# A change to a kernel

A Trainium2 kernel in raw Bass. Each change is traced through the code before it is run; then its result is given, and at the end why.

## The inputs

From the reference program:

~~~python
D_MODEL = 1024
BATCH = 1
SEQ = 512
DEPTH = 1
GRID_W = 64
CTX_LEN = 256
HEAD_DIM = 64
ATT_W = D_MODEL // 2
NA_HEADS = ATT_W // HEAD_DIM
NA_ROWS_MAX = 8
NA_COLS = 16
NA_QCOLS = 16
SG_W = D_MODEL // 4
SG_GROUPS = 4
SG_CHUNK = 128
CV_W = D_MODEL // 4
CV_GROUPS = 4
CV_KERNEL = 31
MIX_W = ATT_W + SG_W + CV_W
N_IN = 3 * ATT_W + 2 * SG_W + 2 * CV_W
D_FF = 256 * ((8 * D_MODEL // 3 + 255) // 256)
FFN_KERNEL = 3
EPS = 1e-6
NEG_INF = -1e30
ATT_HEADS = 8
ATT_WIDTH = ATT_HEADS * HEAD_DIM
CONV_GROUPS = 8
CONV_WIDTH = D_MODEL - ATT_WIDTH
CONV_K = 3
FFN_CONV_K = 3
D_FF_2 = 2816
Q_BLOCK = 128
RMS_EPS = 1e-6
IN_COLS = 3 * ATT_WIDTH + 3 * CONV_WIDTH + 2 * D_MODEL
IN_SPLITS = (ATT_WIDTH, 2 * ATT_WIDTH, 3 * ATT_WIDTH,
             3 * ATT_WIDTH + CONV_WIDTH, 3 * ATT_WIDTH + 2 * CONV_WIDTH,
             3 * ATT_WIDTH + 3 * CONV_WIDTH, 3 * ATT_WIDTH + 3 * CONV_WIDTH + D_MODEL)
_drawn_inputs = setup_inputs
def setup_inputs(seed=0):
    out = dict(first_inputs(seed))
    for name, value in second_inputs(seed + 1).items():
        if name != "x":
            out[name + "_2"] = value
    return out
def setup_inputs(seed=0):
    import zlib
    import numpy as np
    out = dict(_drawn_inputs(seed))
    spreads = {}
    factors = {'norm1_g': 2.992,
     'na_rpb': 4.91,
     'sg_norm_g': 6.116,
     'sg_norm_b': 8.0,
     'sg_b': 3.152,
     'cv_b': 8.0,
     'cv_norm_g': 18.297,
     'cv_norm_b': 40.027,
     'ffn_conv_b': 21.477,
     'norm2_g': 6.006}
    for name, (base, spread) in spreads.items():
        noise = np.random.default_rng([zlib.crc32(name.encode()), seed]).standard_normal(out[name].shape)
        drawn = base * np.exp(spread * noise) if base else spread * noise
        out[name] = __import__('jax').numpy.asarray(drawn.astype(out[name].dtype))
    for name, factor in factors.items():
        out[name] = (out[name] * factor).astype(out[name].dtype)
    return out
~~~

## The kernel

This version passes the check below. Parts that the changes do not touch are left out, as marked.

~~~python
from contextlib import ExitStack
import numpy as np
import concourse.bass as bass
from concourse import mybir
from concourse.alu_op_type import AluOpType as ALU
F32 = mybir.dt.float32
F32R = mybir.dt.float32r
ACT = mybir.ActivationFunctionType
AX = mybir.AxisListType
P = 128
D = 1024
KC = D // P
T = 512
TT = T // P
# ... lines 15 to 18 left out
ATT = HEADS * HD
AC = ATT // P
# ... lines 21 to 26 left out
DFF = 2816
FC = DFF // P
# ... lines 29 to 36 left out
SCALE = HD ** -0.5
EPS = 1e-6
# ... lines 39 to 61 left out
    CONSTS[_name] = (_at, _n)
    _at += _n
N_CONSTS = _at
KEPT = 3
LATE_KEPT = 6
UP_HALVES = 5
# ... lines 68 to 73 stand in the diff
UP_TURN = 5
EARLY_SLOTS = (0, 1, 2, 3, 4, 5, 0, 1, 2, 3, 0, 1)
ADA_TILES = 8
EARLY_ROWS = KC
ROWS_BEFORE_NORM2 = 3 * KC
# ... lines 79 to 81 left out
class Loads:
    def __init__(self, io):
        self.io, self.load, self.tile_load, self.where, self.first, self.n_rows = io, [], [], [], {}, EARLY_ROWS
# ... lines 85 to 92 left out
    def block(self, group, name, o):
        w = self.io[name]
        at = 0
        for n in split_sizes(w.shape[2]):
            self.tile(group, w[o, :, at:at + n, :], n * P, at, n)
            at += n
    def wide(self, group, name, t):
        w = self.io[name]
        self.tile(group, w[t, :, :, :], w.shape[2] * w.shape[3], t * w.shape[2], w.shape[2])
def load_order(io):
# ... lines 103 to 115 left out
    l.tile("last", io["w_out_last"][:, :], OUT_SPLIT * P, 0, OUT_SPLIT)
# ... lines 117 to 132 left out
    for kind, *of in BETWEEN:
        if kind == "conv":
            l.block("between", "w_conv3", 3 * of[0] + of[1])
        else:
            l.block("between", "w_gates2", of[0])
    for o in range(KC):
        l.block("merge", "w_gates2", KC + o)
        l.block("merge", "w_att2", o)
        l.block("merge", "w_convb2", o)
    for o in range(KC):
        l.block("out2", "w_out2", o)
# ... lines 144 to 151 stand in the diff
    fill, turn = [], [0]
    def bank():
        turn[0] += 1
        return NORM_BANKS[(turn[0] - 1) % 2]
    def other(b):
        return NORM_BANKS[1 - NORM_BANKS.index(b)]
    def block(group, kind="product", chunks=KC):
        b = bank()
        return [(1.0, (kind, group, first[group], j, b, j == chunks - 1)) for j in range(chunks)]
# ... lines 161 to 186 left out
    total, done, order, at = sum(w for w, _ in fill), 0.0, [step for _, step in first_of_all], 0
# ... lines 188 to 219 left out
    order, at = [("between", 0)], 1
# ... lines 221 to 232 left out
def two_blocks(nc, io, out):
    with ExitStack() as whole:
        def sb(stack, name, shape, dt=F32):
            return stack.enter_context(nc.sbuf_tensor(name, shape, dt))
        def semaphore(name):
            return whole.enter_context(nc.semaphore(name))
        x = sb(whole, "x_res", [P, KC, T])
        h_hi = sb(whole, "h_hi", [P, KC, T], F32R)
        h_lo = sb(whole, "h_lo", [P, KC, T], F32R)
# ... lines 242 to 246 left out
        squares = sb(whole, "squares", [P, 2, T])
        normed = sb(whole, "normed", [P, 2, T])
        exact = sb(whole, "exact", [P, 2, T])
        small = sb(whole, "small", [P, TT])
        x_total = sb(whole, "x_total", [P, TT])
        both_gains = sb(whole, "both_gains", [P, KC])
        std = sb(whole, "std", [P, 2 * TT])
        rstd = sb(whole, "rstd", [P, 2 * TT])
# ... lines 255 to 258 left out
        banks = whole.enter_context(nc.psum_tensor("banks", [P, 8, T], F32))
        bank = [banks[:, b, :] for b in range(8)]
# ... lines 261 to 317 left out
                y_buf = sb(merge, "y_buf", [P, KC, T])
                products = sb(merge, "products", [P, 4, T])
        with ExitStack() as between_stages:
            late_hi = sb(between_stages, "late_hi", [P, LATE_KEPT, SLOT], F32R)
            late_lo = sb(between_stages, "late_lo", [P, LATE_KEPT, SLOT], F32R)
# ... lines 323 to 329 stand in the diff
        def cols_of(name):
            at, n = COLUMNS[name]
            return cols[:, at:at + n]
        def const(name):
            at, n = CONSTS[name]
# ... lines 335 to 349 left out
            return a.rearrange("p (g r c) -> p r g c", r=ROWS, c=GROUP)
        def rows_of(a):
            return a.rearrange("p (r g c) -> p r g c", r=ROWS, c=GROUP)
        low, high = slice(0, P // 2), slice(P // 2, P)
        loads = load_order(io)
# ... lines 355 to 361 stand in the diff
                at = 0 if n == KC else n - 2 if n < KC else n - KC - 3
                return (late_hi[:, at, :], late_lo[:, at, :]), W["out2"] - 1 if n <= KC else t - KC - 1
            at = (W["out2"] + (n - KC - 1 if n < KC + 4 else n - KC - 6)) % KEPT
            return (w_hi[:, at, :], w_lo[:, at, :]), t - KC - 1 if n < KC + 4 else t - 5 if n < KC + 9 else t - KEPT
        row_load = [i for i, entry in enumerate(loads.load) if entry[0] == "row"]
        MIXER, STEPS = mixer_order(W), stick_order()
        s_c, s_cols, s_consts, s_crow, s_xc, s_sg_small, s_vmid, s_out = (
            semaphore(f"in_{n}") for n in ("c", "cols", "consts", "crow", "xc", "sg_small", "vmid", "out"))
        s_bias = [semaphore(f"in_bias{i}") for i in range(2)]
        s_early = [semaphore(f"in_early{i}") for i in range(6)]
        s_x = [semaphore(f"in_x{i}") for i in range(KC // 2)]
        s_raw = [semaphore(f"in_raw{i}") for i in range(RAW)]
        s_hi = semaphore("tile_hi")
        s_lo = semaphore("tile_ready")
        s_used = semaphore("tile_used")
        s_cleared, s_modulation, s_ada_sums, s_selected = (semaphore(n) for n in ("cleared", "ada_tile", "ada_sums", "ada_selected"))
        s_row = semaphore("ada_row")
        s_ones, s_pads, s_silu_c, s_silu_row = (semaphore(n) for n in ("ones", "pads", "silu_c", "silu_row"))
        s_own = semaphore("vector_own")
        s_own_act = semaphore("scalar_own")
        class Count:
            def __init__(self, sem, base):
                self.sem, self.base = sem, base
            def at(self, n):
                return self.sem, self.base + n
            def chunk(self, k):
                return self.base + k + 1
        NORM_COUNTS = {"square": KC, "add": KC - 2, "sum": 1, "root": 1, "factor": 1, "spread": 1}
        norm_sems = [[semaphore(f"norm{i}_{n}") for n in NORM_COUNTS] for i in range(2)]
        norm_base = [[0] * len(NORM_COUNTS) for _ in range(2)]
        class NormSems:
            def __init__(self, at, **others):
                self.square, self.add, self.sum, self.root, self.factor, self.spread = (
                    Count(*of) for of in zip(norm_sems[at], norm_base[at]))
# ... lines 396 to 403 left out
        n_final.bank = NORM_BANKS[0]
        input_sems = [semaphore(f"input_{n}") for n in ("plain", "exact", "hi", "lo")]
        class InputSems:
            def __init__(self, plain, exact, both):
                self.plain, self.exact, self.hi, self.lo = (
                    Count(sem, KC * stages) for sem, stages in zip(input_sems, (plain, exact, both, both)))
        h_one, h_two, h_three, h_four = (InputSems(*n) for n in ((0, 0, 0), (0, 1, 1), (2, 1, 3), (4, 1, 5)))
        h_ctx = InputSems(0, 0, 0)
        h_ctx.plain, h_ctx.exact, h_ctx.hi, h_ctx.lo = (Count(semaphore(f"context_{n}"), 0) for n in ("plain", "exact", "hi", "lo"))
        s_factor, s_factor_ctx, s_xn, s_mods, s_gains, s_mod = (
            semaphore(n) for n in ("factor", "factor_ctx", "x_normed", "mods", "gains", "mod"))
        s_cv_gate, s_cv_in, s_tap_v = (semaphore(n) for n in ("cv_gate", "cv_in", "tap_v"))
        s_gelu_v, s_gelu_u, s_sg_turned, s_sg_copied, s_sg_centred, s_sg_root, s_sg_ready, s_sg_mixed, s_sg_done = (
            semaphore(n) for n in ("gelu_v", "gelu_u", "sg_turned", "sg_copied", "sg_centred", "sg_root", "sg_ready",
                                   "sg_mixed", "sg_done"))
        s_k_sum, s_k, s_v_sum, s_v, s_q = (semaphore(n) for n in ("k_sum", "k", "v_sum", "v", "q"))
        s_scores, s_max, s_exp, s_recip, s_probs, s_over, s_copied, s_values = (
            semaphore(n) for n in ("scores", "max", "exp", "recip", "probs", "over", "copied", "values"))
        s_gmean, s_gsquare, s_gcentred, s_groot, s_gfactor, s_gspread, s_gnorm, s_cv_out = (
            semaphore(n) for n in ("g_mean", "g_square", "g_centred", "g_root", "g_factor", "g_spread", "g_norm", "cv_out"))
        s_att, s_mix_hi, s_mix_lo, s_x1, s_late = (semaphore(n) for n in ("att", "mix_hi", "mix_lo", "x1", "late_out"))
        s_up_centre, s_up_conv, s_up_silu, s_up_act, s_a_hi, s_a_lo = (
            semaphore(n) for n in ("up_centre", "up_conv", "up_silu", "up_act", "a_hi", "a_lo"))
        s_x1f, s_x1n, s_down_half = semaphore("x1_ffn"), semaphore("x1_normed"), Count(s_late, OUT_SPLIT + 1)
        s_out2_half = Count(s_late, OUT_SPLIT + 2)
        s_minus, s_qk2, s_v2_sum, s_v2 = (semaphore(n) for n in ("minus", "qk2", "v2_sum", "v2"))
        s_zsum, s_third, s_zabs, s_zexp, s_zln, s_spf, s_sp, s_zall, s_zexpw, s_zval, s_gate_raw = (
            semaphore(f"stick_{n}") for n in ("scores", "third", "abs", "exp", "ln", "softplus", "sp", "sums", "weights", "values", "gate"))
        s_cc, s_ccx, s_cc_centre, s_ccb, s_cnv_hi, s_cnv_lo, s_att_hi, s_att_lo = (
            semaphore(n) for n in ("cc", "ccx", "cc_centre", "ccb", "cnv_hi", "cnv_lo", "att_hi", "att_lo"))
        s_gate_a, s_gate_c, s_ga, s_gc, s_m_sum, s_m_hi, s_m_lo = (
            semaphore(n) for n in ("gate_a", "gate_c", "gated_a", "gated_c", "merged", "m_hi", "m_lo"))
        s_y, s_yn, s_x2_v = (semaphore(n) for n in ("y", "y_normed", "x2_v"))
# ... lines 437 to 446 stand in the diff
        def stick_columns(n, j, t=None):
            b, at = stick_place(n, j)
            return b, slice(at + ((j if t is None else t) - j) * P, at + (TT - j) * P)
        VALUES_BANK, BETWEEN_BANKS = STICK, NORM_BANKS
        LAST_HEADS = (AC - 1) * CBLK
        AMONG_LAST_ROUNDS = (1, 2)
        HALF = T // 2
        HALVES = [slice(0, HALF), slice(HALF, T)]
        NT = TT // 2
# ... lines 456 to 462 left out
            return 1 + 2 * half + n
        def piece(half, k):
            i = KC * half + k
            return normed[:, i // 2 % 2, HALVES[i % 2]]
        OUTPUT_UNITS = [(o, slice(0, T)) for o in range(KC - 3)] + [(o, HALVES[half]) for half in range(2) for o in range(KC - 3, KC)]
# ... lines 468 to 473 stand in the diff
            slot = EARLY_SLOTS[i]
            return early[:, slot, :, :], (s_early[slot], 16 * EARLY_SLOTS[:i + 1].count(slot))
        def tensor_program(e):
            freed = {}
            def free(b):
                if b in freed:
                    e.wait_ge(*freed[b])
# ... lines 481 to 485 left out
            def product(dst, lhs_hi, lhs_lo, rhs_hi, rhs_lo, first, last, parts=None, n=0):
                if parts is not None:
                    e.wait_ge(parts[0], n)
                with_high(dst, lhs_hi, lhs_lo, rhs_hi, first)
                if parts is not None:
                    e.wait_ge(parts[1], n)
                return with_low(dst, lhs_hi, rhs_lo, last)
            def tile_of(t):
                e.wait_ge(s_lo, t + 1)
                return kept_at(t)[0]
            def linear_steps(t, n_tiles, b, src_hi, src_lo, ready=None, need=None):
                for i in range(n_tiles):
                    k0, count, _ = loads.where[t + i]
# ... lines 499 to 508 left out
            def linear(*of, **more):
                for _ in linear_steps(*of, **more):
                    pass
            def side_by_side(t, banks, src_hi, src_lo, ready, need=None):
                parts = [tile_of(t + i) for i in range(2)]
                k0, count, _ = loads.where[t]
# ... lines 515 to 527 left out
            def half_parts(t, b, half, src_hi, src_lo, at=0, order=range(KC), ready=None, need=None, done=None):
                hi, lo = tile_of(t)
                tok = HALVES[half]
# ... lines 531 to 553 left out
            def side_by_side_halves(half, tiles, banks, ready, need, done, between):
                blocks = [half_parts(t, b, half, h_hi, h_lo, at=HALF * half, ready=ready, need=need, done=done) for t, b in zip(tiles, banks)]
# ... lines 556 to 561 left out
            def sum_over_partitions(b, part, nt, first, last):
                for t in range(nt):
                    done = e.matmul(bank[b][:, t:t + 1], part[:, t * P:(t + 1) * P], ones[:, :], start=(first and t == 0),
                                    stop=(last and t == nt - 1), skip_group_check=True)
                return done
# ... lines 567 to 573 left out
            def spread(b, f, nt):
                for t in range(nt):
                    done = e.matmul(bank[b][:, t * P:(t + 1) * P], f[:, t:t + 1].to_broadcast([P, P]), identity, start=True, stop=True)
                return done
# ... lines 578 to 607 left out
            def values_high(k, banks, src, ready):
# ... lines 609 to 617 left out
                _, lo = tile_of(t)
                for n, b in enumerate(banks):
                    e.matmul(bank[b][:, :], src[:, k, n * P:(n + 1) * P], lo[:, w], start=False, stop=False)
            def values_low(k, banks, src, ready):
                hi, _ = tile_of(W["v"] + k // 2)
# ... lines 623 to 824 left out
                hi, lo = tile_of(W["last"])
# ... lines 826 to 928 left out
            for i in range(4):
                k0, count, _ = loads.where[W["v2"] + i]
                hi, lo = tile_of(W["v2"] + i)
                for t, b in enumerate(v_banks):
                    if i == 0:
                        free(b)
                    for j in range(count):
                        k, w, tok = k0 + j, slice(j * ATT, (j + 1) * ATT), slice(t * P, (t + 1) * P)
# ... lines 937 to 949 left out
            def stick_scores(c):
# ... lines 951 to 960 left out
                for n, j in ((0, 0), (1, 0), (0, 2), (1, 1), (0, 1), (1, 3), (1, 2), (0, 3)):
                    part = (low, high)[n]
# ... lines 963 to 1034 left out
            def output_sums(half):
# ... lines 1036 to 1047 left out
                output_sum(NORM_BANKS[half], half, SCALED_SQUARES).then_inc(n_post.sum.sem, 1)
                freed[NORM_BANKS[half]] = (s_x2_total, half + 1)
            def output_spreads(half):
# ... lines 1051 to 1057 left out
                done.then_inc(n_post.spread.sem, 1)
# ... lines 1059 to 1061 left out
                for j, _ in enumerate(half_steps(W["out2"] + o, b, half, m_hi, m_lo, done=s_used if half else s_late)):
# ... lines 1063 to 1071 left out
            tiles = [W["up2"] + n for n in range(UP_HALVES)]
            side_by_side_halves(0, tiles, places, (h_four.hi.sem, h_four.lo.sem), fourth_ready, None, {1: output_sums, 5: output_spreads})
            side_by_side_halves(1, tiles, places, (h_four.hi.sem, h_four.lo.sem), fourth_ready, s_used, {})
            for half in range(2):
                freed[NORM_BANKS[half]] = h_four.plain.at(KC * (half + 1))
            for o in range(2 * FC):
                b = (turn + o) % 6
                if o >= UP_HALVES:
# ... lines 1080 to 1128 stand in the diff
                nonlocal kept
                for t in range(kept, min(upto, N_TILES)):
                    i, n = loads.tile_load[t], loads.where[t][2]
                    e.wait_ge(s_raw[i % RAW], 16 * (i // RAW + 1))
                    (hi, _), last = kept_at(t)
                    if last >= 0:
                        e.wait_ge(s_used, last + 1)
                    e.activation(hi[:, 0:n], raw[:, i % RAW, 0:n], ACT.Copy).then_inc(s_hi, 1)
                kept = max(kept, upto)
            def square(n, k, src, total, part, ring=2, scale=1.0):
                if k > ring:
                    e.wait_ge(*n.add.at(k - ring))
                e.activation(part if k else total, src, ACT.Square, scale=scale).then_inc(n.square.sem, 1)
            def root(n, nt, count=1):
                e.wait_ge(*n.sum.at(count))
                e.wait_ge(s_cols, 16)
                e.activation(std[:, n.at:n.at + nt], bank[n.bank][:, 0:nt], ACT.Sqrt, scale=1.0 / D, bias=col("eps")).then_inc(n.root.sem, 1)
            def split_hi(src, dst, done):
                e.activation(dst, src, ACT.Copy).then_inc(done, 1)
            def modulated(k):
# ... lines 1149 to 1152 left out
                e.activation(grid_of(h_hi[:, k, :]), rows_of(x_normed(k)), ACT.Identity, scale=gains[:, k, 0:1],
                             bias=mods[:, k, 0:1]).then_inc(h_one.hi.sem, 1)
                e.activation(exact[:, k % 2, :], x_normed(k), ACT.Identity, scale=gains[:, k, 0:1],
                             bias=mods[:, k, 0:1]).then_inc(h_one.exact.sem, 1)
            def context(k):
# ... lines 1158 to 1161 left out
                e.activation(hc_hi[:, k, :], xc[:, k, :], ACT.Identity, scale=gains[:, k, 1:2],
                             bias=mods[:, k, 1:2]).then_inc(h_ctx.hi.sem, 1)
                e.activation(normed[:, k % 2, 0:CTX], xc[:, k, :], ACT.Identity, scale=gains[:, k, 1:2],
                             bias=mods[:, k, 1:2]).then_inc(h_ctx.exact.sem, 1)
# ... lines 1166 to 1173 left out
            e.wait_ge(*n_one.spread.at(1))
            e.activation(factor, bank[n_one.bank][:, :], ACT.Copy).then_inc(s_factor, 1)
# ... lines 1176 to 1188 left out
            e.wait_ge(*n_ctx.spread.at(1))
            e.activation(factor_ctx, bank[n_ctx.bank][:, 0:CTX], ACT.Copy).then_inc(s_factor_ctx, 1)
# ... lines 1191 to 1226 left out
            def exponents(i):
# ... lines 1228 to 1231 left out
                for n in range(2):
                    e.activation(probs[u][:, n, :], bank[n][:, :], ACT.Exp, bias=soft[:, u, n:n + 1],
                                 accum_out=soft[:, u, 2 + n:3 + n]).then_inc(s_exp, 1)
# ... lines 1235 to 1273 left out
            def gate_copied(half, b):
                e.wait_ge(s_sg_turned, half + 1)
                for t in (2 * half, 2 * half + 1):
                    e.activation(sg_v[:, t, :], bank[b][:, t % 2 * SG:(t % 2 + 1) * SG], ACT.Copy,
                                 accum_out=sums[:, t:t + 1]).then_inc(s_sg_copied, 1)
# ... lines 1279 to 1362 left out
                             bias=col("eps")).then_inc(n_two.root.sem, 1)
# ... lines 1364 to 1454 left out
            for c in range(2 * AC):
                prepare(W["qk2"] + c + 3)
                e.wait_ge(s_used, W["qk2"] + c + 1)
                dst, scale = (q2[:, c, :], SCALE) if c < AC else (k2[:, c - AC, :], 1.0)
# ... lines 1459 to 1491 left out
            def between(i):
# ... lines 1493 to 1502 left out
                elif n[0] == 1:
# ... lines 1504 to 1506 left out
                    e.activation(exact[:, c % 2, :], normed[:, c % 2, :], ACT.Copy,
                                 scale=col("conv_mix_w_2", 3 * c + 2)).then_inc(s_cc_centre, 1)
# ... lines 1509 to 1534 left out
            def output_unit(u):
                o, tok = OUTPUT_UNITS[u]
# ... lines 1537 to 1539 left out
                e.activation((parts_of if u else totals)[Y_SQUARES][:, tok], src, ACT.Square).then_inc(n_post.square.sem, 1)
                e.activation(y_buf[:, o, tok], src, ACT.Copy, scale=col("norm_mix_post_2", o)).then_inc(s_y, 1)
                if added_before(u):
                    e.wait_ge(*n_four.add.at(added_before(u)))
                e.activation((parts_of if u else totals)[SCALED_SQUARES][:, tok], src, ACT.Square,
                             scale=col("norm_mix_post_2", o)).then_inc(n_four.square.sem, 1)
            def post_root(half):
                at = n_post.at + NT * half
                e.wait_ge(*n_post.sum.at(2 * half + 1))
                e.activation(std[:, at:at + NT], bank[(NORM_BANKS[1], (turn + KC - 1) % 6)[half]][:, 0:NT], ACT.Sqrt, scale=1.0 / D,
                             bias=col("eps")).then_inc(n_post.root.sem, 1)
            def fourth_root(half):
                at = n_four.at + NT * half
                e.wait_ge(s_x2_total, half + 1)
                e.activation(std[:, at:at + NT], small[:, NT * half:NT * half + NT], ACT.Sqrt).then_inc(n_four.root.sem, 1)
            def fourth_hi(half, k):
                e.wait_ge(*h_four.plain.at(KC * half + k + 1))
                split_hi(piece(half, k), h_hi[:, k, HALVES[half]], h_four.hi.sem)
            e.wait_ge(s_m_lo, KC)
            prepare(W["out2"] + 5)
            for o in range(KC - 3):
                prepare(W["out2"] + (7, 9, 11, 12, 13)[o])
                e.wait_ge(s_used, W["out2"] + o + 1)
# ... lines 1563 to 1569 left out
            e.wait_ge(s_used, W["out2"] + KC - 2)
            output_unit(KC)
            e.wait_ge(s_used, W["out2"] + KC - 1)
# ... lines 1573 to 1575 left out
            e.wait_ge(s_used, W["out2"] + KC)
# ... lines 1577 to 1589 left out
            for f in range(FC):
# ... lines 1591 to 1593 left out
                for n, (dst, w) in enumerate(((u, 3 * f + 2), (y, 3 * (FC + f) + 2))):
                    e.wait_ge(s_used, W["up2"] + 2 * f + n + 1)
                    if f >= 2:
                        e.wait_ge(*s_a2_lo.at(f - 1))
                    e.activation(dst, bank[b[n]][:, :], ACT.Copy, scale=col("conv_ffn_w_2", w)).then_inc(s_up2_centre.sem, 1)
                    if n == 0:
                        prepare(W["up2"] + max(2 * f + 4, 8))
                e.wait_ge(*s_up2_conv.at(2 * f + 2))
                e.activation(y, y, ACT.Gelu_apprx_tanh).then_inc(s_up2_gelu.sem, 1)
                e.wait_ge(*s_up2_act.at(f + 1))
                split_hi(u, a2_hi[:, f, :], s_a2_hi.sem)
                if 2 <= f < 4:
# ... lines 1606 to 1633 stand in the diff
                nonlocal kept
                for t in range(kept, min(upto, N_TILES)):
                    i, n, (hi, lo) = loads.tile_load[t], loads.where[t][2], kept_at(t)[0]
                    e.wait_ge(s_hi, t + 1)
                    e.tensor_tensor(lo[:, 0:n], raw[:, i % RAW, 0:n], hi[:, 0:n].bitcast(F32),
                                    ALU.subtract).then_inc(s_lo, 1)
                kept = max(kept, upto)
# ... lines 1641 to 1646 left out
            def add(n, k, total, part):
# ... lines 1648 to 1650 left out
                e.tensor_tensor(total, total, part, ALU.add).then_inc(n.add.sem, 1)
            def reciprocal_root(n, nt):
                e.wait_ge(*n.root.at(1))
                e.reciprocal(rstd[:, n.at:n.at + nt], std[:, n.at:n.at + nt]).then_inc(n.factor.sem, 1)
            def row(w):
                nonlocal rows_done
                e.wait_ge(s_silu_row, 1)
                e.tensor_tensor_reduce(out=w, in0=w, in1=silu_row[:, :], scale=1.0, scalar=0.0, op0=ALU.mult, op1=ALU.add,
                                       accum_out=mod_raw[:, rows_done:rows_done + 1]).then_inc(s_row, 1)
# ... lines 1660 to 1670 left out
            def modulation_ready(first, count):
                e.wait_ge(s_row, KC * (first + count - 2))
# ... lines 1673 to 1675 left out
            def tap(n):
                nonlocal taps
                for i in range(taps, min(taps + n, CC * TAPS)):
                    c, k = i // TAPS, i % TAPS
                    src, acc = cv_in[:, c, k:k + T], cv_acc[:, c, :]
                    if k == 0:
                        e.wait_ge(s_cv_in, c + 1)
                        e.wait_ge(s_pads, 2)
                        e.tensor_scalar(acc, src, col("cv_w", i), col("cv_b", c), ALU.mult, ALU.add).then_inc(s_tap_v, 1)
# ... lines 1685 to 2153 left out
            def cross(u):
                o, tok = OUTPUT_UNITS[u]
# ... lines 2156 to 2159 left out
            def output_add(u, what, part_sem, add_sem):
                tok = OUTPUT_UNITS[u][1]
# ... lines 2162 to 2195 left out
            def added_y(half, k):
                i, tok = KC * half + k, HALVES[half]
# ... lines 2198 to 2203 left out
                e.tensor_tensor(x[:, k, tok], x[:, k, tok], y_buf[:, k, tok], ALU.add).then_inc(s_x2_v, 1)
            def fourth_plain(half, k):
# ... lines 2206 to 2208 left out
                e.wait_ge(s_x2_v, i + 1)
                e.scalar_tensor_tensor(out=piece(half, k), in0=x[:, k, HALVES[half]], scalar=col("norm_ffn_pre_2", k),
                                       in1=bank[NORM_BANKS[half]][:, HALF:T], op0=ALU.mult, op1=ALU.mult).then_inc(h_four.plain.sem, 1)
# ... lines 2212 to 2256 left out
            for f in range(FC):
                u, y = normed[:, f % 2, :], exact[:, f % 2, :]
                for n, dst in enumerate((u, y)):
                    src, w = bank[(turn + 2 * f + n) % 6][:, :], 3 * (n * FC + f)
                    e.wait_ge(*s_up2_centre.at(2 * f + n + 1))
                    step(before(src, dst, col("conv_ffn_w_2", w), 2))
                    then()
                    before(src, dst, col("conv_ffn_w_2", w + 1), 1).then_inc(s_up2_conv.sem, 1)
                    if n == 0:
                        low(W["up2"] + 8)
                e.wait_ge(*s_up2_gelu.at(f + 1))
                e.tensor_tensor(u, u, y, ALU.mult).then_inc(s_up2_act.sem, 1)
                e.wait_ge(*s_a2_hi.at(f + 1))
# ... lines 2270 to 2300 stand in the diff
            e.wait_ge(*h_ctx.lo.at(KC))
            bias(0)
            bias(1)
            e.wait_ge(s_row, EARLY_ROWS)
            e.wait_ge(s_v, TT)
            e.dma_start(v_mid[low, :, :], v_loc[high, 0:CBLK - 1, :]).then_inc(s_vmid, 16)
            e.dma_start(v_mid[high, :, :], v_loc[low, 1:CBLK, :]).then_inc(s_vmid, 16)
            e.dma_start(sg_small[:, :], io["sg_small"]).then_inc(s_sg_small, 16)
# ... lines 2309 to 2311 left out
        def sync_program(e):
            def load(first, beyond):
                for i in range(first, beyond):
                    if i >= RAW:
                        kind, _, _, n = loads.load[i - RAW]
                        if kind == "row":
                            e.wait_ge(s_row, n + 1)
                        else:
                            e.wait_ge(s_lo, n + 1)
                    _, src, n, _ = loads.load[i]
                    dst = raw[:, i % RAW, 0:n]
                    if len(src.shape) == 3:
                        dst = dst.rearrange("p (k n) -> p k n", k=src.shape[1])
                    e.dma_start(dst, src).then_inc(s_raw[i % RAW], 16)
            def load_early(first, beyond):
                for i in range(first, beyond):
# ... lines 2328 to 2332 left out
                    if i < ADA_TILES:
                        e.dma_start(tiles, io["ada_turned"][i, :, :, :]).then_inc(there, 16)
                    else:
                        n = 2 * (i - ADA_TILES)
                        e.dma_start(tiles, io["ada_rows"][n:n + 2, :, :].rearrange("t p n -> p t n")).then_inc(there, 16)
            def load_x(i):
                e.dma_start(x[:, 2 * i:2 * i + 2, :], io["x"][:, 2 * i:2 * i + 2, :]).then_inc(s_x[i], 16)
            e.dma_start(silu_c[:, :, :], io["c_cols"]).then_inc(s_c, 16)
            for i in range(KC // 2):
                load_x(i)
            e.dma_start(consts[:, :], io["consts"]).then_inc(s_consts, 16)
            e.dma_start(cols[:, :], io["cols"]).then_inc(s_cols, 16)
# ... lines 2345 to 2348 left out
            e.dma_start(xc[:, :, :], io["ctx"]).then_inc(s_xc, 16)
            load_early(4, 6)
            load(2, 3)
            load_early(6, ADA_TILES)
            e.dma_start(silu_row[:, :], io["c_row"]).then_inc(s_crow, 16)
            load_early(ADA_TILES, ADA_TILES + 1)
            load(3, 4)
            load_early(ADA_TILES + 1, ADA_TILES + 2)
            load(4, 5)
# ... lines 2358 to 2368 stand in the diff
        vector_program(nc.vector)
        gpsimd_program(nc.gpsimd)
        sync_program(nc.sync)
def columns(v):
    return v.reshape(-1, P).T
def tap_columns(w):
    return w.T.reshape(-1, P, w.shape[0]).transpose(1, 0, 2).reshape(P, -1)
def by_feature(v):
    return v.T.reshape(-1, P, v.shape[0]).transpose(1, 0, 2)
def blocks(w):
    k, n = w.shape
    return w.reshape(k // P, P, n // P, P).transpose(2, 1, 0, 3)
def wide(w):
# ... lines 2382 to 2387 stand in the diff
    i = np.arange(P)
    group = (i[:, None] // HD == i[None, :] // HD) / float(CV // 4)
    tri = -(i[:, None] >= i[None, :]).astype(np.float32)
    causal = np.where(i[:, None] < i[None, :], 0.0, NEG)
    selector = np.zeros((P, 4))
    for part in range(4):
        for n in range(2):
            selector[32 * part + n, 2 * (part % 2) + n] = 1.0
# ... lines 2396 to 2409 left out
def laid_out(i):
# ... lines 2411 to 2413 left out
    small = {
# ... lines 2415 to 2421 left out
        "norm_ffn_pre_2": columns(i["norm_ffn_pre_2"][0]), "norm_ffn_post_2": columns(i["norm_ffn_post_2"][0]),
        "conv_mix_w_2": tap_columns(i["conv_mix_w_2"][0]), "conv_ffn_w_2": tap_columns(i["conv_ffn_w_2"][0]),
        "eps": np.full((P, 1), EPS, np.float32), "eps_square": np.full((P, 1), EPS * EPS, np.float32),
        "one": np.ones((P, 1), np.float32),
    }
# ... lines 2427 to 2432 stand in the diff
        np.broadcast_to(i["sg_norm_g"][0], (P, SG)), np.broadcast_to(i["sg_norm_b"][0], (P, SG)),
        i["sg_w"][0].transpose(2, 0, 1).reshape(P, -1)], axis=1)
    arrays = {
        "x": by_feature(i["x"][0]), "ctx": by_feature(i["ctx"][0]),
        "cols": np.concatenate([small[n] for n, _ in COLUMN_SIZES], axis=1),
        "consts": shape_constants(),
        "c_cols": np.stack([columns(i["c"][0]), columns(i["c_ctx"])], axis=2),
# ... lines 2440 to 2442 left out
        "c_row": np.broadcast_to(i["c"][0], (P, D)),
        "ada_rows": ada_w[:, 2 * D:].T.reshape(4 * KC, P, D),
        "w_cv": np.stack([a_blocks, g_blocks], axis=1).reshape(2 * CC, P, KC, P),
        "w_sg_v": blocks(w_in[:, o_v:o_a]), "w_sg_u": blocks(w_in[:, o_u:o_v]),
        "w_q": blocks(w_in[:, 0:ATT]), "w_k": blocks(w_in[:, ATT:2 * ATT]), "w_v": wide(w_in[:, 2 * ATT:3 * ATT]),
        "w_out": w_out, "w_out_last": w_out[:OUT_SPLIT, :, KC - 1, :].transpose(1, 0, 2).reshape(P, -1),
        "w_ffn_up": blocks(i["ffn_w_up"][0]), "w_ffn_down": blocks(i["ffn_w_down"][0]),
        "w_qk2": blocks(w_in2[:, 0:2 * ATT]), "w_v2": wide(w_in2[:, 2 * ATT:3 * ATT]),
# ... lines 2451 to 2457 stand in the diff
    import concourse.bacc as bacc
    from concourse.bass_utils import run_bass_kernel_spmd
    arrays = laid_out({name: np.asarray(v) for name, v in inputs.items()})
# ... lines 2461 to 2468 stand in the diff
~~~

## The check

Each version is built for the chip and then run in the instruction-level simulator with its race detector on. The run must end, and the outputs must be finite and agree with the reference within bounds. A version can fail by a data race, a semaphore race, a deadlock, NaN or inf, wrong values, a read of memory that it has not written, or a refusal by the build. The simulator fills memory that was never written with NaN and refuses most reads of bytes that still belong to an earlier tile.

## Change 1, to the kernel above

~~~diff
--- before.py
+++ after.py
@@ -68,6 +68,8 @@
 OUT_UNITS = 11
 STICK = 5
 RAW = 3
+TURN = 32
+RESIDENT = 4
 NORM_BANKS = (6, 7)
 OUT_ORDER = [0, 1, 4, 5, 6, 7, 2, 3]
 OUT_SPLIT = 5
@@ -144,8 +146,8 @@
     for f in range(FC):
         l.block("up2", "w_up2", f)
         l.block("up2", "w_up2", FC + f)
-    for o in range(KC):
-        l.block("down2", "w_down2", o)
+    for t in range(FC):
+        l.wide("down2", "w_down2", t)
     return l
 ROUND_WEIGHTS = [1.2] * 4 + [1.05] * 8 + [0.8, 1.2] + [0.7] * 4
 def mixer_order(first):
@@ -323,7 +325,8 @@
         with ExitStack() as ffn2:
             a2_hi = sb(ffn2, "a2_hi", [P, FC, T], F32R)
             a2_lo = sb(ffn2, "a2_lo", [P, FC, T], F32R)
-            y2_buf = sb(ffn2, "y2_buf", [P, KC, T])
+            x_turned = sb(ffn2, "x_turned", [P, TT, TT, KC, TURN])
+            dump = sb(ffn2, "dump", [P, T])
         def col(name, i=0):
             at = COLUMNS[name][0] + i
             return cols[:, at:at + 1]
@@ -355,7 +358,9 @@
         W = loads.first
         N_TILES = len(loads.tile_load)
         def kept_at(t):
-            n = t - W["out2"]
+            n, late = t - W["out2"], t - (N_TILES - RESIDENT)
+            if late >= 0:
+                return tuple(h[:, 2 * late:2 * late + 2, :].rearrange("p k n -> p (k n)") for h in (h_hi, h_lo)), W["down2"] - 1
             if n < 3:
                 return (w_hi[:, t % KEPT, :], w_lo[:, t % KEPT, :]), t - KEPT
             if n <= KC or KC + 4 <= n < KC + 6:
@@ -437,10 +442,10 @@
         s_x1_total, s_cross, s_cross_add, s_x2_total = (semaphore(n) for n in ("x1_total", "cross", "cross_add", "x2_total"))
         s_up2_centre, s_up2_conv, s_up2_gelu, s_up2_act, s_a2_hi, s_a2_lo = (
             Count(sem, FC) for sem in (s_up_centre, s_up_conv, s_up_silu, s_up_act, s_a_hi, s_a_lo))
-        s_y2_half, s_last, s_last_sq, s_last_add, s_last_sum, s_last_root, s_last_f, s_last_spread = (
-            semaphore(n) for n in ("y2_half", "last", "last_square", "last_add", "last_sum", "last_root", "last_factor",
-                                   "last_spread"))
-        s_y2, s_yn2, s_x3 = Count(s_y, OUT_UNITS), Count(s_yn, 2 * KC), Count(s_x2_v, 2 * KC)
+        s_y2, s_y2_sq, s_y2_bias, s_y2_root, s_y2_f, s_y2_scaled, s_x_turned, s_x_moved, s_gain_row = (
+            semaphore(n) for n in ("y2", "y2_square", "y2_bias", "y2_root", "y2_factor", "y2_scaled", "x_turned", "in_x_moved",
+                                   "in_gain_row"))
+        s_x3 = Count(s_x2_v, 2 * KC)
         STICK_PARTS = (slice(0, 2), slice(2, STICK))
         def stick_place(n, j):
             return {0: (n, 0), 1: (2 + n, 0), 2: (4, n * 2 * P), 3: (2 + n, 3 * P)}[j]
@@ -468,6 +473,14 @@
         Y_SQUARES, CROSS, SCALED_SQUARES = range(3)
         totals = [exact[:, 0, :], products[:, 0, :], products[:, 1, :]]
         parts_of = [exact[:, 1, :], products[:, 2, :], products[:, 3, :]]
+        sums_low, sums_high, y2_root, y2_bias = std[:, 0:TT], std[:, TT:2 * TT], x_total, small
+        gain_row = squares
+        def x_by_token(t, g):
+            return x[:, 2 * t + g, :]
+        def y2_scaled(t, g):
+            if g == 0:
+                return (normed, exact)[t // 2][:, t % 2, :]
+            return x_turned[:, t, 0:2, :, :].rearrange("p t k f -> p (t k f)")
         def added_before(u):
             return sum(1 for v in range(1, u) if OUTPUT_UNITS[v][0] < KC - 1)
         def early_at(i):
@@ -1080,49 +1093,32 @@
                     linear(W["up2"] + o, 1, b, h_hi, h_lo)
                 freed[b] = s_up2_conv.at(o + 1)
             turn = (turn + 2 * FC) % 6
-            for o in range(KC - 1):
-                b = (turn + o) % 6
-                linear(W["down2"] + 3 * o, 3, b, a2_hi, a2_lo, (s_a2_hi.sem, s_a2_lo.sem) if o == 0 else None, s_a2_lo.chunk)
-                freed[b] = s_y2.at(o + 1)
-            turn = (turn + KC - 1) % 6
-            o = KC - 1
-            product_banks = [turn, (turn + 1) % 6]
-            factor_banks = [(turn + 2) % 6, (turn + 3) % 6]
-            def last_product(half, i):
-                t = W["down2"] + 3 * o + i
-                k0, count, _ = loads.where[t]
-                hi, lo = tile_of(t)
-                b, tok = product_banks[half], HALVES[half]
-                if i == 0:
+            y2_banks = ([turn, (turn + 1) % 6, *NORM_BANKS], [(turn + n) % 6 for n in range(2, 6)])
+            def token_products(n, j, t):
+                g, k = 2 * n // FC, (2 * n + j) % FC
+                (hi, lo), tok, w = kept_at(W["down2"] + n)[0], slice(t * P, (t + 1) * P), slice(j * T, (j + 1) * T)
+                b = y2_banks[g][t]
+                if k == 0:
                     free(b)
-                for j in range(count):
-                    k, w = k0 + j, slice(j * P, (j + 1) * P)
-                    done = product(bank[b][:, 0:HALF], hi[:, w], lo[:, w], a2_hi[:, k, tok], a2_lo[:, k, tok], k == 0, k == FC - 1)
-                if half == 1:
-                    done.then_inc(s_used, 1)
-                elif i == 2:
-                    done.then_inc(s_last, 1)
-            def last_sums(half):
-                b = NORM_BANKS[half]
-                free(b)
-                e.wait_ge(s_last_add, KC - 2)
-                sum_over_partitions(b, exact[:, 0, HALVES[half]], NT, True, False)
-                e.wait_ge(s_last_sq, KC - 1 + half + 1)
-                sum_over_partitions(b, squares[:, half, 0:HALF], NT, False, True).then_inc(s_last_sum, 1)
-            def last_spread(half):
-                b, at = factor_banks[half], NT * half
-                e.wait_ge(s_last_f, half + 1)
-                free(b)
-                spread(b, rstd[:, at:at + NT], NT).then_inc(s_last_spread, 1)
-            for i in range(3):
-                last_product(0, i)
-            last_sums(0)
-            last_product(1, 0)
-            last_spread(0)
-            last_product(1, 1)
-            last_product(1, 2)
-            last_sums(1)
-            last_spread(1)
+                return product(bank[b][:, :], a2_hi[:, k, tok], a2_lo[:, k, tok], hi[:, w], lo[:, w], k == 0, k == FC - 1)
+            for n in range(FC - RESIDENT):
+                e.wait_ge(s_lo, W["down2"] + n + 1)
+                for j in range(2):
+                    if 2 * n + j < FC:
+                        e.wait_ge(*s_a2_hi.at(2 * n + j + 1))
+                        e.wait_ge(*s_a2_lo.at(2 * n + j + 1))
+                    for t in range(TT):
+                        done = token_products(n, j, t)
+                        if t == TT - 1 and j == 1:
+                            done.then_inc(s_used, 1)
+                        elif 2 * n + j == FC - 1:
+                            done.then_inc(s_y2, 1)
+            e.wait_ge(s_lo, N_TILES)
+            for t in range(TT):
+                for n in range(FC - RESIDENT, FC):
+                    for j in range(2):
+                        done = token_products(n, j, t)
+                done.then_inc(s_y2, 1)
         def scalar_program(e):
             kept = 0
             def prepare(upto):
@@ -1606,28 +1602,27 @@
                     prepare(W["up2"] + f + 9)
             turn = (turn + 2 * FC) % 6
             e.preload_act_table(ACT.Sqrt)
-            for o in range(KC - 1):
-                prepare(W["down2"] + 3 * o + 5)
-                e.wait_ge(s_used, W["down2"] + 3 * o + 3)
-                b = bank[(turn + o) % 6][:, :]
-                if o >= 3:
-                    e.wait_ge(s_last_add, o - 2)
-                e.activation(squares[:, (o - 1) % 2, :] if o else exact[:, 0, :], b, ACT.Square).then_inc(s_last_sq, 1)
-                e.activation(y2_buf[:, o, :], b, ACT.Copy, scale=col("norm_ffn_post_2", o)).then_inc(s_y2.sem, 1)
+            y2_banks = ([turn, (turn + 1) % 6, *NORM_BANKS], [(turn + n) % 6 for n in range(2, 6)])
+            def y2_square(t, g):
+                if t or g:
+                    e.wait_ge(s_y2_sq, TT * g + t)
+                e.activation(dump[:, :], bank[y2_banks[g][t]][:, :], ACT.Square,
+                             accum_out=(sums_low, sums_high)[g][:, t:t + 1]).then_inc(s_y2_sq, 1)
+            prepare(W["down2"] + FC // 2 + 2)
+            for t in range(TT):
+                if t < TT - 1:
+                    e.wait_ge(s_y2, t + 1)
+                else:
+                    e.wait_ge(s_used, W["down2"] + FC // 2)
+                y2_square(t, 0)
             prepare(N_TILES)
-            turn = (turn + KC - 1) % 6
-            for half in range(2):
-                if half == 0:
-                    e.wait_ge(s_last, 1)
-                else:
-                    e.wait_ge(s_used, N_TILES)
-                e.wait_ge(s_last_add, KC - 2)
-                b = bank[(turn + half) % 6][:, 0:HALF]
-                e.activation(squares[:, half, 0:HALF], b, ACT.Square).then_inc(s_last_sq, 1)
-                e.activation(y2_buf[:, KC - 1, HALVES[half]], b, ACT.Copy, scale=col("norm_ffn_post_2", KC - 1)).then_inc(s_y2_half, 1)
-                e.wait_ge(s_last_sum, half + 1)
-                e.activation(std[:, NT * half:NT * half + NT], bank[NORM_BANKS[half]][:, 0:NT], ACT.Sqrt, scale=1.0 / D,
-                             bias=col("eps")).then_inc(s_last_root, 1)
+            for t in range(TT):
+                e.wait_ge(s_y2, TT + t)
+                y2_square(t, 1)
+                e.wait_ge(s_y2_bias, 1)
+                e.wait_ge(s_y2_sq, TT + t + 1)
+                e.activation(y2_root[:, t:t + 1], sums_high[:, t:t + 1], ACT.Sqrt, scale=1.0 / D,
+                             bias=y2_bias[:, t:t + 1]).then_inc(s_y2_root, 1)
         def vector_program(e):
             kept = own = taps = rows_done = 0
             def low(upto):
@@ -2270,31 +2265,40 @@
                 e.tensor_tensor(a2_lo[:, f, :], u, a2_hi[:, f, :].bitcast(F32), ALU.subtract).then_inc(s_a2_lo.sem, 1)
                 low(W["up2"] + (f + 9 if f < 3 else 2 * f + 6))
             turn = (turn + 2 * FC) % 6
-            def last_add(k):
-                e.wait_ge(s_last_sq, k + 1)
-                if k > 1:
-                    e.wait_ge(s_last_add, k - 1)
-                e.tensor_tensor(exact[:, 0, :], exact[:, 0, :], squares[:, (k - 1) % 2, :], ALU.add).then_inc(s_last_add, 1)
-            for o in range(KC - 1):
-                low(W["down2"] + 3 * o + 5)
-                if o >= 2:
-                    last_add(o - 1)
-            last_add(KC - 2)
+            y2_banks = ([turn, (turn + 1) % 6, *NORM_BANKS], [(turn + n) % 6 for n in range(2, 6)])
+            def turn_x(k):
+                e.transpose(x_turned[:, :, :, k, :].rearrange("p q t f -> p t q f"),
+                            x[:, k, :].rearrange("p (t q f) -> p t q f", t=TT, q=TT)).then_inc(s_x_turned, 1)
+            def scale_y2(t, g):
+                e.tensor_tensor(y2_scaled(t, g), bank[y2_banks[g][t]][:, :], gain_row[:, g, :], ALU.mult).then_inc(s_y2_scaled, 1)
+            low(W["down2"] + 3)
+            for k in range(KC // 2):
+                turn_x(k)
+            low(W["down2"] + 4)
+            for k in range(KC // 2, KC):
+                turn_x(k)
+            low(W["down2"] + FC // 2 + 2)
+            e.wait_ge(s_gain_row, 16)
+            for t in range(TT):
+                if t < TT - 1:
+                    e.wait_ge(s_y2, t + 1)
+                else:
+                    e.wait_ge(s_used, W["down2"] + FC // 2)
+                scale_y2(t, 0)
+            e.wait_ge(s_y2_sq, TT)
+            e.tensor_scalar(y2_bias[:, :], sums_low, 1.0 / D, EPS, ALU.mult, ALU.add).then_inc(s_y2_bias, 1)
             low(N_TILES)
-            turn = (turn + KC - 1) % 6
-            for half in range(2):
-                tok, at = HALVES[half], NT * half
-                e.wait_ge(s_last_root, half + 1)
-                e.reciprocal(rstd[:, at:at + NT], std[:, at:at + NT]).then_inc(s_last_f, 1)
-                e.wait_ge(s_last_spread, half + 1)
-                e.wait_ge(*s_y2.at(KC - 1))
-                e.wait_ge(s_y2_half, half + 1)
-                factors = bank[(turn + 2 + half) % 6][:, 0:HALF].unsqueeze(1).to_broadcast([P, 2, HALF])
-                for k in range(0, KC, 2):
-                    y, into, i = y2_buf[:, k:k + 2, tok], x[:, k:k + 2, tok], KC // 2 * half + k // 2
-                    e.tensor_tensor(y, y, factors, ALU.mult).then_inc(s_yn2.sem, 1)
-                    e.wait_ge(*s_yn2.at(i + 1))
-                    e.tensor_tensor(into, into, y, ALU.add).then_inc(s_x3.sem, 1)
+            e.wait_ge(s_x_moved, 16 * TT * TT)
+            for t in range(TT):
+                e.wait_ge(s_y2, TT + t)
+                scale_y2(t, 1)
+                e.wait_ge(s_y2_root, t + 1)
+                e.reciprocal(rstd[:, t:t + 1], y2_root[:, t:t + 1]).then_inc(s_y2_f, 1)
+                e.wait_ge(s_y2_f, t + 1)
+                e.wait_ge(s_y2_scaled, TT + t + 1)
+                for g in range(2):
+                    e.scalar_tensor_tensor(out=x_by_token(t, g), in0=y2_scaled(t, g), scalar=rstd[:, t:t + 1], in1=x_by_token(t, g),
+                                           op0=ALU.mult, op1=ALU.add).then_inc(s_x3.sem, 1)
         def gpsimd_program(e):
             def bias(c):
                 e.dma_start(biased[:, c % 2, :, :, :, :, :], io["bias"][c, :, :, :, :, :, :]).then_inc(s_bias[c % 2], 16)
@@ -2358,11 +2362,24 @@
             load_early(ADA_TILES + 2, ADA_TILES + 3)
             load(5, 6)
             load_early(ADA_TILES + 3, ADA_TILES + EARLY_ROWS // 2)
-            load(6, len(loads.load))
-            for i in range(KC):
-                half, k = i // (KC // 2), 2 * i % KC
-                e.wait_ge(*s_x3.at(i + 1))
-                e.dma_start(out[:, k:k + 2, HALVES[half]], x[:, k:k + 2, HALVES[half]]).then_inc(s_out, 16)
+            at = loads.tile_load[W["up2"] + 2 * KC]
+            load(6, at)
+            e.dma_start(gain_row[:, :, :], io["gain_row"]).then_inc(s_gain_row, 16)
+            for q in range(TT):
+                for a in range(0, TT, 2):
+                    beyond = loads.tile_load[W["down2"] + 8 + 2 * q + a // 2]
+                    load(at, beyond)
+                    at = beyond
+                    e.wait_ge(s_x_turned, KC)
+                    for part in (a, a + 1):
+                        columns_of = slice(part % 2 * T // 2, (part % 2 + 1) * T // 2)
+                        e.dma_start(x[TURN * q:TURN * (q + 1), part // 2:KC:2, columns_of],
+                                    x_turned[TURN * part:TURN * (part + 1), q, :, :, :].rearrange("p t k f -> p t (k f)")).then_inc(s_x_moved, 16)
+            load(at, len(loads.load))
+            for t in range(TT):
+                for g in range(2):
+                    e.wait_ge(*s_x3.at(2 * t + g + 1))
+                    e.dma_start(out[:, t, g * T:(g + 1) * T], x_by_token(t, g)).then_inc(s_out, 16)
             e.wait_ge(s_out, 16 * KC)
         tensor_program(nc.tensor)
         scalar_program(nc.scalar)
@@ -2382,6 +2399,7 @@
     k, n = w.shape
     per = SLOT // n
     return w.reshape(k // P // per, per, P, n).transpose(0, 2, 1, 3)
+TURNED_FEATURES = np.arange(D).reshape(KC, TT, TURN).transpose(1, 0, 2).reshape(-1)
 def row_and_column(p):
     return p // GROUP % ROWS, p // (GROUP * ROWS) * GROUP + p % GROUP
 def shape_constants():
@@ -2427,6 +2445,7 @@
     b_cols, c_cols = blocks(w_in2[:, 3 * ATT:4 * ATT]), blocks(w_in2[:, 4 * ATT:5 * ATT])
     x_cols = blocks(w_in2[:, 5 * ATT:6 * ATT])
     a_blocks, g_blocks = blocks(w_in[:, o_a:o_g]), blocks(w_in[:, o_g:o_g + CV])
+    w_down2 = i["w_down_2"][0][:, TURNED_FEATURES]
     w_out = blocks(i["w_out"][0])[:, :, OUT_ORDER, :]
     sg_small = np.concatenate([
         np.repeat(i["sg_b"][0], SG // 4, axis=0).reshape(SC, P, P).transpose(1, 0, 2).reshape(P, -1),
@@ -2451,7 +2470,9 @@
         "w_conv3": np.stack([c_cols, x_cols, b_cols], axis=1).reshape(3 * AC, P, KC, P),
         "w_gates2": blocks(w_in2[:, 6 * ATT:6 * ATT + 2 * D]),
         "w_att2": blocks(i["w_att_branch_2"][0]), "w_convb2": blocks(i["w_conv_branch_2"][0]),
-        "w_out2": blocks(i["w_out_2"][0]), "w_up2": blocks(i["w_up_2"][0]), "w_down2": blocks(i["w_down_2"][0]),
+        "w_out2": blocks(i["w_out_2"][0]), "w_up2": blocks(i["w_up_2"][0]),
+        "w_down2": np.concatenate([wide(w_down2[:, g * T:(g + 1) * T]) for g in range(2)]),
+        "gain_row": np.broadcast_to(i["norm_ffn_post_2"][0][TURNED_FEATURES].reshape(2, T), (P, 2, T)),
     }
     return {name: np.ascontiguousarray(a) for name, a in arrays.items()}
 def kernel(**inputs):
@@ -2461,8 +2482,10 @@
     nc = bacc.Bacc("TRN2", target_bir_lowering=False, num_devices=1)
     io = {name: nc.dram_tensor(f"in_{name}", a.shape, mybir.dt.from_np(a.dtype), kind="ExternalInput").ap()
           for name, a in arrays.items()}
-    out = nc.dram_tensor("out_x", (P, KC, T), F32, kind="ExternalOutput").ap()
+    out = nc.dram_tensor("out_x", (P, TT, D), F32, kind="ExternalOutput").ap()
     two_blocks(nc, io, out)
     result = run_bass_kernel_spmd(nc, [{f"in_{name}": a for name, a in arrays.items()}], core_ids=[0])
     got = result.results[0]["out_x"]
-    return np.ascontiguousarray(got.transpose(2, 1, 0).reshape(1, T, D))
+    result = np.empty((T, D), np.float32)
+    result[:, TURNED_FEATURES] = got.transpose(1, 0, 2).reshape(T, D)
+    return result.reshape(1, T, D)
~~~

### Trace

1. Hunks in order.
 - TURN=32, RESIDENT=4 added.
 - `down2` loads become 22 wide tiles.
 - `y2_buf` gives way to `x_turned` [P,4,4,8,32] and `dump` [P,512].
 - `kept_at` puts the last four tiles in `h_hi`/`h_lo`.
 - Semaphores are swapped: eight out, nine in.
 - Aliases: `sums_low/high` on `std`, `y2_root` on `x_total`, `y2_bias` on `small`, `gain_row` on `squares`.
 - The tensor tail makes token-major products in eight banks; the scalar tail squares with `accum_out`; the vector tail transposes x, scales and adds.
 - The sync tail loads the gain row, moves x by 16 DMAs and stores by token.
 - The host permutes weights, gains and output.

2. Tile shapes. With a 1024-element slot, `wide` on [2816,512] has per=2 and gives [11,P,2,512]; two joined give 22 tiles. Each load is 1024 elements. A resident view `h_hi[:, 2*late:2*late+2, :]` is 2·512 = 1024 elements, late 0..3 covering all eight chunks. Sizes agree.

3. Is h still being read when a resident tile lands? The last user is `W["down2"] - 1`, so `prepare` waits `s_used >= W["down2"]`, after every up2 product. `lo` follows `s_hi`. Closed by `e.wait_ge(s_used, last + 1)`.

4. Indices of `token_products`. n=0: g=0, k=0,1. n=10: 20//22=0, k=20,21. n=11: g=1, k=0. n=21: g=1, k=21. Each bank starts at k==0 and stops at k==21; groups open together sit in separate banks, so no `first_mm` clears another's bits. Output is 128 tokens by 512 columns, one bank exactly.

5. Which banks are free? With o=38..43 in up2, bank (new turn + m)%6 belongs to o=38+m. Group 0 takes m=0,1 and banks 6, 7; group 1 takes m=2..5. `free(b)` waits the recorded `s_up2_conv` or `h_four.plain` count. The vector's conv follows the scalar's centre, so both readers are finished.

6. Counts of `s_y2` and `s_used`. At n=10, j=1, t=0,1,2 raise `s_y2` to 1,2,3, while t=3 raises `s_used` to W+11. Readers wait t+1 for t<3 and `W["down2"] + FC // 2` = W+11 for t=3. Group 1 brings `s_y2` to 4..7, and its readers wait `TT + t` = 4..7. The non-resident tiles end at `s_used` = W+18; tile W+17 needs only W+15. No count is missing.

7. Can the ring deadlock? Call W["down2"] d.
 - The vector's f=21 `low` reaches up2+48 = d+4, so tile d+3 needs d used. PE tile 0 needs k=0,1 and conv counts 39, 40 (f=19), already reached.
 - Scalar's `prepare(d+13)` needs at most `s_used` d+10, with k up to 19; all a2 are then available.
 - Sync loads through d+7 need `s_lo` d+5. The vector transposes x before producing tile d+4, and those transposes wait for no later load.
 - Later beyond values are d+9, d+10, up to d+15; load d+14 needs `s_lo` d+12, and the vector reaches d+13 before turning to y2.
 - PE finishes n=10 from tiles already lowered. Both engines then proceed to N_TILES; d+17 waits for d+14 used, whose group 1 banks are free. The chain runs out.

8. Transpose geometry. VectorE transposes 32x32 blocks, as the Trainium skill states under VectorE. Block (part,t,q) puts x[32part+j,k,128t+32q+i] at x_turned[32part+i,q,t,k,j]. The DMA sends partitions 32part.. to 32q.., dim1 part//2+2t, column 256(part%2)+32k+j. Thus x_by_token(t,g) holds token 128t+32q+i and position 256part+32k+j. `TURNED_FEATURES` maps that position to feature 128k+32part+j. Weights, gains and host scatter use this same order. For part=3, q=2, the destination is partitions 64..95, indices 1,3,5,7 and columns 256..511: inside x, shape [32,4,256] on both sides.

9. Does a move overwrite x before it is read? All eight transposes increment `s_x_turned`; sync has `e.wait_ge(s_x_turned, KC)` before each pair. Does scaled group 1 overwrite `x_turned` before it is moved? The vector waits `s_x_moved, 16 * TT * TT` = 256, exactly 16 moves times 16. A DMA semaphore shared by DMAs in flight together is unsafe at partial counts; this wait is for the full total. Closed.

10. `gain_row` in `squares`: the DMA has no wait of its own. Loading through up2+15 requires `s_lo` for up2+12. `low` reaches 14 only at f=4, well inside the second FFN, after its norm. The printed FFN uses `normed` and `exact`, not `squares`. Any use in left-out lines cannot be checked.

11. Small buffers. `dump` rewrites are ordered by `s_y2_sq` at TT*g+t. `y2_bias` waits four squares; `y2_root` waits the bias and its own fifth to eighth square. Reciprocal waits `s_y2_root` t+1; the fused add waits `s_y2_f` t+1 and `s_y2_scaled` TT+t+1. The value is sqrt(low/D+EPS+high/D), which is the RMS. Output waits `s_x3` 2t+g+1, and 8 stores give 128. `normed`/`exact` as group 0 scratch are written after the product chain has consumed all a2.

12. New memory. `x_turned` equals `y2_buf`, 16384 bytes; growth is `dump`'s 2048. The total cannot be formed. First writes to `x_turned` follow tile d+3's `hi`, hence PE past d.

13. Same-bank readers. Scalar `y2_square(t, g)` and vector `scale_y2(t, g)` wait on the same PE event and both read `y2_banks[g][t]`; no printed wait orders them. The Trainium skill, under PSUM, says a ScalarE read and VectorE read of the same bank and quadrant overlapping in time raise a collision on the chip. Neither access writes, so the bytes are not in conflict by value. Whether the detector counts two reads is not shown by the check's text, which does name bank conflicts. This remains open and is the chief danger.

14. Weighing. Counts, slots, addresses, permutation and progress all close. The riskiest data reuse is x overwritten by token, closed by `e.wait_ge(s_x_turned, KC)` and the wait for 256. The one unclosed item is the read-read meeting in step 13, possible as a bank conflict if reads alone are flagged. Forecast: a pass more likely than not, with a data race as the main alternative.

Verdict before the run: it passes the check (chance of passing: 62 in 100).

### Result

The version failed with a data race.

~~~text
PsumBankConflict: PSUM bank conflict (core 0): Activation READ(banks) and the earlier DVE READ(banks) both use PSUM bank 2, partitions 0-31, and nothing orders them: the earlier instruction is DVE instruction #1044 and engine Activation is only synchronized with DVE instructions through #1041.
Prior Instruction I-12291 : DVE TensorTensor wait:S[y2]>=1 out=[dt.float32@normed_set:[[1024, 128], [1, 512]]] in=[dt.float32@banks_set+1024:[[4096, 128], [1, 512]], dt.float32@squares_set:[[1024, 128], [1, 512]]] op=AluOpType.mult  update:S[y2_scaled]++1
Current Instruction I-10015 : ACT Activation wait:S[y2]>=1 out=[dt.float32@dump_set:[[512, 128], [1, 512]], dt.float32@std_set:[[8, 128], [1, 1]]] in=[dt.float32@banks_set+1024:[[4096, 128], [1, 512]], 0, 1, 0] func=ActivationFunctionType.Square  update:S[y2_square]++1
~~~

## Trying a fix

Step 13 found this: DVE #1044, `scale_y2(0, 0)`, and the Activation `y2_square(0, 0)` both wait only for `s_y2` 1 and read bank 2. A repair must order each pair in both groups; `s_y2_sq` already counts every square.

~~~diff
--- before.py
+++ after.py
@@ -2271,4 +2271,5 @@
                             x[:, k, :].rearrange("p (t q f) -> p t q f", t=TT, q=TT)).then_inc(s_x_turned, 1)
             def scale_y2(t, g):
+                e.wait_ge(s_y2_sq, TT * g + t + 1)
                 e.tensor_tensor(y2_scaled(t, g), bank[y2_banks[g][t]][:, :], gain_row[:, g, :], ALU.mult).then_inc(s_y2_scaled, 1)
             low(W["down2"] + 3)
~~~

Square (t, g) is increment TT * g + t + 1, so the vector read now follows the scalar read in all eight banks. No cycle appears: the group 0 squares need nothing from the scaling, and `s_y2_bias` comes before `low(N_TILES)`. The increments are chained, so later ones follow the counted ones. No memory is added. What remains is a fault that the early stop hid, in the x moves, the aliases or the host permutation. Chance of passing: 85 in 100.

The patched version passed the check.

The run confirms that the added wait in `scale_y2` removes the conflict and that no second fault was hidden in this check, though the patched version was not run on a chip. The patch cures the fault in both groups and gives up the overlap of the two reads of one bank. The vector's older waits on `s_y2` and `s_used` before each call, and on `s_y2_sq` at `TT`, are now implied and could go.

## Why change 1 failed

Two engines may not access one PSUM bank and quadrant at the same time, and two reads count as well. The rule is on the Trainium skill's PSUM page, and the check enforces it. On a chip, `PSUM_COLLISION` and wrong read data are the measured result when a ScalarE read and a VectorE read overlap, which is likely here since one event releases both. Before the change only ScalarE read the `down2` products in PSUM, while VectorE worked from their scaled copy in `y2_buf`.

The trace in hindsight. Step 13 found the missing wait but discounted it with "Neither access writes, so the bytes are not in conflict by value", supposing that the checker might ignore two reads. The rule it cited covers two reads as well, so step 14 should have forecast a failure. Step 13 was also wrong that the check's text names bank conflicts: the printed check lists a data race and no bank conflict. The second FFN shows the needed pattern in print: the vector engine waits for `s_up2_centre` before it reads a bank that the scalar engine has read.

Step 11 gave a false reason as well. The group 0 scaling does not come after all of a2 is consumed, since group 1 products are still ahead. What frees `normed` and `exact` is that PE at n=10, j=1 waits for the last count of `s_a2_lo`, which follows the last reads of `u` and `y`. The conclusion stands. Step 14 also called the meeting of the two reads "The one unclosed item", although step 10 had left the uses of `squares` in left-out lines unchecked and step 12 could not form the memory total.

To carry over. When a change lets two engines access the same PSUM bank and quadrant, look for a wait that orders the two accesses; that both are reads does not excuse its absence.
